# A change to a kernel

A Trainium2 kernel in Tile. Each change is traced through the code before it is run; then its result is given, and at the end why.

## The inputs

From the reference program:

~~~python
D_MODEL = 1024
BATCH = 1
SEQ = 512
DEPTH = 1
GRID_W = 64
CTX_LEN = 256
D_MIX = D_MODEL
HG_WIDTH = D_MIX // 2
HG_HEAD_DIM = 128
HG_HEADS = HG_WIDTH // HG_HEAD_DIM
ML_WIDTH = D_MIX - HG_WIDTH
ML_HEADS = 4
ML_V_DIM = ML_WIDTH // ML_HEADS
ML_QK_DIM = ML_V_DIM // 2
ML_QK_WIDTH = ML_HEADS * ML_QK_DIM
N_ML_GATES = 4 * ML_HEADS
IN_SIZES = (HG_WIDTH, HG_WIDTH, HG_WIDTH, HG_WIDTH, HG_WIDTH, ML_QK_WIDTH, ML_QK_WIDTH, ML_WIDTH, ML_WIDTH, N_ML_GATES)
D_IN = 5 * HG_WIDTH + 2 * ML_QK_WIDTH + 2 * ML_WIDTH + N_ML_GATES
CONV_K = 3
D_FF = 2816
CHUNK = 64
N_MOD = 9
EPS = 1e-6
kernel_name = 'hybrid_hgrn2_mlstm_macaron_dit_layer'
_first_inputs = setup_inputs
_narrow_inputs = setup_inputs
~~~

The reference program's inputs, by name, type and shape:

~~~text
x: float32 [1, 512, 1024]
c: float32 [1, 1024]
ctx: float32 [1, 256, 1024]
c_ctx: float32 [1024]
w_mod: float32 [1, 1024, 9216]
b_mod: float32 [1, 9216]
norm1_w: float32 [1, 1024]
ffn1_w1: float32 [1, 1024, 5632]
ffn1_w2: float32 [1, 2816, 1024]
norm2_w: float32 [1, 1024]
w_in: float32 [1, 1024, 4112]
ml_gate_b: float32 [1, 16]
ml_conv_w: float32 [1, 3, 3, 512]
ml_conv_b: float32 [1, 512]
hg_lb_logits: float32 [2, 2, 512]
hg_norm_w: float32 [1, 512]
ml_norm_w: float32 [1, 512]
w_out: float32 [1, 1024, 1024]
norm3_w: float32 [1, 1024]
ffn2_w1: float32 [1, 1024, 5632]
ffn2_w2: float32 [1, 2816, 1024]
final_norm_w: float32 [1024]
~~~

## The kernel

This version passes the check below. Parts that the changes do not touch are left out, as marked.

~~~python
from contextlib import ExitStack
import concourse.bass as bass
import concourse.tile as tile
from concourse import mybir
from concourse.masks import make_identity
F32 = mybir.dt.float32
F32R = mybir.dt.float32r
AF = mybir.ActivationFunctionType
ALU = mybir.AluOpType
P = 128
DM = 1024
KT = DM // P
NC_ = 256
NL = 512
NT = NC_ + NL
DFF = 2816
NJ = DFF // P
EPS = 1e-6
NMOD = 9
CST, NCST = [], 0
for _n, _w in (("nw", 32), ("bmod", 72), ("gb", 1), ("cw", 36), ("cbias", 4), ("hgw", 4), ("mlw", 4)):
    CST.append((_n, NCST, _w))
    NCST += _w
CTX, LAT, LAT_A, LAT_B = (0, NC_), (NC_, NL), (NC_, 256), (NC_ + 256, 256)
ONES = [(m, 1) for m in range(KT)]
FOUR = [(0, 4)] + [(m, 1) for m in range(4, KT)]
CTX_MODS = (0, 1, 2, 3, 4)
SHIFT_V = (5, 7)
ROOT_P = (2, 4, 6)
MIXER = ("iv1 ck0 mq0 vals0 ck1 rows0 cq1 cols0 iv0 vals1 cq0 pair0 pair0 pair0 pair1 prep0 prep0 fin4 scan0 "
         "pair1 scan0 prep1 state0 pair1 prep1 state0 prep2 scan1 scan1 state1 prep2 state1 prep3 scan2 fin0 "
         "fin5 scan2 prep3 gate0 fin1 state2 gate5 state2 scan3 gate1 scan3 gate7 state3 fin2 gate2 gate6 "
         "state3 gate4 fin3 gate3").split()
W_MK, W_MQ, W_MV, W_I, W_FF, W_FB, W_Q, W_G, W_O, W_N = 0, 2, 4, 8, 12, 16, 20, 24, 28, 32
class Engine:
    def __init__(self, builder, engine):
        self.builder, self.engine = builder, engine
    def __getattr__(self, name):
        f = getattr(self.engine, name)
        if not callable(f):
            return f
        def issue(*a, **kw):
            r = f(*a, **kw)
            if self.builder.ordered:
                self.builder.tc.keep_in_program_order(r)
            return r
        return issue
class Engines:
    def __init__(self, builder, nc):
        self.sync = nc.sync
        for n in ("tensor", "vector", "scalar", "gpsimd"):
            setattr(self, n, Engine(builder, getattr(nc, n)))
class Space1:
    def __init__(self, builder, pool):
        self.b, self.pool = builder, pool
        self.x = pool.tile([P, KT + 1, NT], F32, name="x")
    def tile(self, shape, dt, name=None, bufs=None):
        return self.pool.tile(shape, dt, name="six", bufs=8)
    half_tile = lambda self, shape: self.tile(shape, F32R)
    quad = lambda self, dt: self.pool.tile([P, DM], dt, name="four", bufs=5)
    pair = lambda self: self.pool.tile([P, DM], F32R, name="two", bufs=2)
    wide = lambda self: self.b.modp.tile([P, NT], F32, name="wm", bufs=2)
    sums = lambda self, j: [self.quad(F32) for _ in range(2)]
    rows = lambda self, j, i: self.x[:, 2 * ((j + 2) % 4) + i, :]
    up = lambda self, j: self.rows(j, 0).rearrange("p (h t) -> p h t", h=2)
    gate = lambda self, j: self.rows(j, 1)
    def last(self):
        t = self.pair()
        return t[:, :DM // 2], t[:, DM // 2:]
    def operands(self):
        ts = {i: [self.half_tile([P, 4, 384]) for _ in range(2)] for i in (1, 0, 2, 3)}
        self.T = [lambda q, t=ts[i]: tuple(x[:, q, :] for x in t) for i in range(4)]
        return [[ts[i]] for i in range(4)]
class Builder:
    ordered = False
    def __init__(self, tc, T, out):
        self.tc, self.T, self.out = tc, T, out
        self.nc = Engines(self, tc.nc)
    def split(self, hi, lo, src):
        nc = self.nc
        nc.scalar.activation(hi, src, AF.Copy)
        nc.vector.tensor_tensor(out=lo, in0=src, in1=hi.bitcast(F32), op=ALU.subtract)
# ... lines 83 to 91 stand in the diff
        nc.scalar.activation(sq, x, AF.Square)
        if lane not in S:
            S[lane] = sq
            return lambda: None
        eng = nc.gpsimd if lane == "p" else nc.vector
        return lambda: eng.tensor_tensor(out=S[lane], in0=S[lane], in1=sq, op=ALU.add)
    def rms_sum(self, accs, n):
        nc, nt = self.nc, n // P
        pss = self.aux.tile([P, 512], F32, name="aux")
        for i, acc in enumerate(accs):
            for t in range(nt):
                nc.tensor.matmul(pss[:, t:t + 1], lhsT=acc[:, t * P:(t + 1) * P], rhs=self.ones[:, 0:1],
                                 start=(i == 0 and t == 0), stop=(i == len(accs) - 1 and t == nt - 1))
        ms = self.small.tile([P, 8], F32, name="hms")[:, :nt]
        self.ts(ms, pss[:, :nt], 1.0 / DM, ALU.mult, EPS, ALU.add)
        return ms
    def rms_diag(self, ms):
        nt = ms.shape[1]
        r = self.small.tile([P, 8], F32, name="hr")[:, :nt]
        self.nc.gpsimd.tensor_tensor(out=r, in0=ms, in1=self.mhalf[:, :nt], op=ALU.pow)
        dg = self.wide("nm_x" if nt > 2 else "dg", nt * P)
        self.tt(dg.rearrange("p (t s) -> p t s", s=P), self.ident.rearrange("p (o s) -> p o s", o=1).broadcast_to([P, nt, P]),
                r.rearrange("p (t o) -> p t o", o=1).broadcast_to([P, nt, P]), ALU.mult)
        return dg
    def wide(self, name, n):
        return self.tmp.tile([P, 512 if name != "dg" else 256], F32, name=name, bufs=1 if name == "dg" else 2)[:, :n]
    def rms_spread(self, dg):
        R = self.aux.tile([P, 512], F32, name="aux")
        self.nc.tensor.matmul(R[:, :dg.shape[1]], lhsT=self.ones, rhs=dg, start=True, stop=True)
        return R
    def rpow(self, ss, n, f):
        ms = self.small.tile([P, 8], F32, name="hms")
        self.ts(ms[:, :n], ss, f, ALU.mult, EPS, ALU.add)
        r = self.small.tile([P, 8], F32, name="hr")
        self.nc.gpsimd.tensor_tensor(out=r[:, :n], in0=ms[:, :n], in1=self.mhalf[:, :n], op=ALU.pow)
        return r[:, :n]
    def seg_x(self, seg, k):
        lo, n = seg
        return self.xc[k][:, lo:lo + n] if lo < NC_ else self.x[k][:, lo - NC_:lo - NC_ + n]
    def seg_norm(self, seg, i, box, keep=None):
        lo, n = seg
        m = self.mod_c if lo < NC_ else self.mod_l
        x, c = (self.xcT, lo) if lo < NC_ else (self.xT, lo - NC_)
        def pair(k):
            R = box["R"]
            pairs = lambda name: self.wide(name, 512).rearrange("p (q t) -> p q t", q=2)
            t = pairs("nm_x")
            u = pairs("nm_y") if keep is None else keep[:, k:k + 2, c:c + n]
            hi, lo_ = self.xhT[:, k:k + 2, lo:lo + n], self.xlT[:, k:k + 2, lo:lo + n]
            self.tt(t, x[:, k:k + 2, c:c + n], R[:, :n].rearrange("p (o t) -> p o t", o=1).broadcast_to([P, 2, n]),
                    ALU.mult)
            for q in range(2):
                kw = dict(scale=m[:, i + 1, k + q:k + q + 1], bias=m[:, i, k + q:k + q + 1])
                self.nc.scalar.activation(hi[:, q], t[:, q], AF.Identity, **kw)
                self.nc.scalar.activation(u[:, q], t[:, q], AF.Identity, **kw)
            self.tt(lo_, u, hi.bitcast(F32), ALU.subtract)
        return [lambda k=k: pair(k) for k in range(0, KT, 2)]
    def tick(self):
        if self.todo:
            f = self.todo.pop(0)
# ... lines 152 to 156 left out
    def after(self, seg, S, then):
        box = {}
        n = seg[1]
        def sums():
            box["ms"] = self.rms_sum(list(S.values()), n)
        def diag():
            box["dg"] = self.rms_diag(box["ms"])
        def spread():
            box["R"] = self.rms_spread(box["dg"])
        more = then(box)
        self.todo += [None, lambda: (sums(), diag()), None, None, spread, *more]
    def mm_seg(self, tiles, seg, last=0):
        lo, n = seg
        def step(k, i):
            wh, wl, bank, c = tiles[i]
            ks = slice(k * P, (k + 1) * P)
            one = i and tiles[i - 1][2] is bank
            two = i + 1 < len(tiles) and tiles[i + 1][2] is bank
            self.gemm3(bank[:, c:c + n], wh[:, ks], wl[:, ks], self.xh[k][:, lo:lo + n], self.xl[k][:, lo:lo + n],
# ... lines 176 to 183 left out
    def mod_tile(self, i, k):
        nc = self.nc
        wm = self.modp.tile([P, DM], F32, name="wm", bufs=2)
        nc.sync.dma_start(out=wm, in_=self.T["w_mod"][i * KT + k])
        for which, dst in ((0, self.mod_l), (1, self.mod_c)):
            if which and i not in CTX_MODS:
                continue
            scr = self.modp.tile([P, DM], mybir.dt.bfloat16, name="mod_scr", bufs=1)
            nc.vector.tensor_tensor_reduce(out=scr, in0=wm, in1=self.cb[:, which, :], scale=1.0, scalar=0.0,
                                           op0=ALU.mult, op1=ALU.add, accum_out=dst[:, i, k:k + 1])
    def mod_finish(self, i, norm=None):
        nc = self.nc
        for which, dst in ((0, self.mod_l), (1, self.mod_c)):
            if which and i not in CTX_MODS:
                continue
            d = dst[:, i, :]
            nc.vector.tensor_tensor(out=d, in0=d, in1=self.bmod[:, i, :], op=ALU.add)
            if i in (1, 4, 7):
                nc.vector.scalar_tensor_tensor(out=d, in0=d, scalar=1.0, in1=self.nw[:, i // 3, :],
# ... lines 203 to 205 left out
    def load_w(self, src, spare=None):
        nc = self.nc
        raw = self.wp.tile([P, DM], F32, name="wraw", bufs=2)
        hi = spare() if spare else self.wp.tile([P, DM], F32R, name="whi")
        lo = spare() if spare else self.wp.tile([P, DM], F32R, name="wlo")
        nc.sync.dma_start(out=raw, in_=src)
        self.split(hi, lo, raw)
        return hi, lo
    def gemm3(self, dst, wh, wl, xh, xl, k, nk, start=None, stop=None):
        nc = self.nc
        s = (k == 0) if start is None else start
        e = (k == nk - 1) if stop is None else stop
        nc.tensor.matmul(dst, lhsT=wh, rhs=xh, start=s, stop=False)
        nc.tensor.matmul(dst, lhsT=wh, rhs=xl, start=False, stop=False)
        nc.tensor.matmul(dst, lhsT=wl, rhs=xh, start=False, stop=e)
    def up_half(self, w1, j, W, c0, T, space):
        nc, H = self.nc, DM // 2
        half = lambda w: (w[:, :H], w[:, H:])
        pair = lambda: (self.wp.tile([P, DM], F32R, name="whi"), self.wp.tile([P, DM], F32R, name="wlo"))
        u, g = (self.wp.tile([P, DM], F32, name="wraw", bufs=2) for _ in range(2))
        for i, raw in ((0, g), (1, u)):
            nc.sync.dma_start(out=raw, in_=w1[j, i])
# ... lines 228 to 237 left out
        yield
        ws = pair()
        self.split(*ws, s21)
        yield
        bank = lambda: self.ps.tile([P, 512], F32, name="mm")[:, :W]
        b, a = bank(), bank()
        def product(bank, w, at, x, start, stop):
            for q in range(4):
                ks = slice(at + q * P, at + (q + 1) * P)
                xh, xl = x(q)
                for i, (l, r) in enumerate(((w[0], xh), (w[0], xl), (w[1], xh))):
                    nc.tensor.matmul(bank, lhsT=l[:, ks], rhs=r, start=(start and q == 0 and i == 0),
                                     stop=(stop and q == 3 and i == 2), skip_group_check=True)
        block = lambda k0, c: lambda q: tuple(t[k0 + q][:, c:c + W] for t in (self.xh, self.xl))
# ... lines 252 to 255 left out
        nc.scalar.copy(out=p1, in_=b)
        product(a, wa, H, block(4, c0), True, True)
        self.tt(p1, a, p1, ALU.add)
        yield
        wr = pair()
        self.split(*wr, s34)
        yield
        product(b, ws, 0, T2, False, True)
        nc.scalar.copy(out=u2, in_=b)
        yield
        c = bank()
        product(c, ws, H, T1, True, True)
        yield
# ... lines 269 to 271 left out
        nc.scalar.copy(out=g2, in_=b)
        self.tt(g2, c, g2, ALU.add)
        yield
        product(b, wd, 0, T4, False, True)
        nc.scalar.activation(g1, b, AF.Silu, scale=-1.0)
        nc.scalar.activation(g2, g2, AF.Silu, scale=-1.0)
# ... lines 278 to 281 left out
        yield sg
# ... lines 283 to 304 left out
    def half_operands(self, x, W, T):
        b11, b12, b21, b22 = (x[:, k:k + 4, c:c + W] for k in (0, 4) for c in (0, W))
        t1, t2, t3, t4 = b11, b22, b12, b21
        def sums():
            self.tt(t1, b11, b12, ALU.subtract)
            self.tt(t3, b22, b12, ALU.subtract)
            self.tt(t2, b22, t1, ALU.add)
            self.tt(t4, t2, b21, ALU.subtract)
            self.ts(t2, t2, -1.0, ALU.mult)
        def part(i, t):
            for q, (hi, lo) in enumerate(T[i]):
                n = 4 // len(T[i])
                self.split(hi, lo, t[:, n * q:n * q + n])
        return [sums] + [lambda i=i, t=t: part(i, t) for i, t in ((1, t2), (0, t1), (2, t3), (3, t4))]
    def down(self, parts, seg, m0, width, pool, gate, S=None, final=None, off=0):
        nc = self.nc
        lo, w = seg
        banks = [pool.tile([P, 512], F32, name="aux" if pool is self.aux else "mm") for _ in range(width)]
        for q, (h, l, ah, al) in enumerate(parts):
            for m in range(m0, m0 + width):
                ms = slice(m * P, (m + 1) * P)
                self.gemm3(banks[m - m0][:, :w], h[:, ms], l[:, ms], ah[:, lo - off:lo - off + w],
                           al[:, lo - off:lo - off + w], q, len(parts))
        for m in range(m0, m0 + width):
            x = self.seg_x(seg, m)
            self.stt(x, banks[m - m0][:, :w], gate[:, m:m + 1], x, ALU.mult, ALU.add)
            if S is not None:
                self.todo_add()
                self.todo_add = self.sq_add(S, m, x, w)
                if final is not None:
                    nc.scalar.activation(x, x, AF.Copy, scale=final[:, m:m + 1])
# ... lines 336 to 338 left out
    def down_last(self, last, segs, then, **kw):
        for i, (seg, gate) in enumerate(segs):
            S = {}
# ... lines 342 to 347 left out
    def ffn1(self, space, first, more, hook, mods, ahead, then):
        nc, T = self.nc, self.T
# ... lines 350 to 352 left out
        def mm(part, half, k, joint=False):
            ws, pss = part
# ... lines 355 to 366 left out
        ps = [(ws, [bank(self.ps, "mm"), bank(self.ps, "mm"), bank(self.aux, "aux") if q else bank(self.ps, "mm")])
# ... lines 368 to 375 left out
        self.ordered = True
        for j, p in enumerate(ps):
            act(p, j, self.tmp.tile([P, NT], F32))
        self.ordered = False
# ... lines 380 to 383 left out
        for j in (2, 3):
# ... lines 385 to 390 left out
            if j == 2:
                ws = [self.load_w(w1[3, half]) for half in range(2)]
# ... lines 393 to 399 left out
        def load_h(g, q):
            k0 = 4 * g + 2 * q
            hi, lo = (space.half_tile([P, 2, NT]) for _ in range(2))
            for i in range(2):
                raw = space.quad(F32)[:, :NT]
# ... lines 405 to 423 left out
        segs = [(seg, m[:, 2, :]) for seg, m in ((LAT_A, self.mod_l), (LAT_B, self.mod_l), (CTX, self.mod_c))]
# ... lines 425 to 442 left out
        for i, (ah, al) in enumerate(group[5]):
            hi, lo = (space.quad(F32R) for _ in range(2))
# ... lines 445 to 449 left out
    def ffn2(self, w1, w2, gate, first, then, final, fast):
# ... lines 451 to 458 left out
        def mm(part, half, k):
            ws, pss = part
# ... lines 461 to 496 left out
        parts, turns, late = [], [], {}
# ... lines 498 to 531 left out
    def fast_operands(self, pool, first=4):
        nc = self.nc
        x = pool.tile([P, KT, NL], F32, name="s")
        low = pool.tile([P, 4, 4, 256], F32R, name="tl")
# ... lines 536 to 541 left out
        return dict(x=x, make=make, t=[part(i) for i in range(4)], pool=pool, first=first)
    def ffn_load(self, w1, j, spare=None):
        ws = [self.load_w(w1[j, 0]), self.load_w(w1[j, 1], spare)]
        return ws, [self.ps.tile([P, 512], F32, name="mm") for _ in range(2)]
    def proj(self, ids, ctx, spare=None):
        nc = self.nc
        psc = self.ps.tile([P, 512], F32, name="mm") if ctx else None
        res = []
        for q, i in enumerate(ids):
            wh, wl = self.load_w(self.T["wi"][i], None if q else spare)
            pl = self.ps.tile([P, 512], F32, name="mm")
# ... lines 553 to 562 left out
        banks = [self.ps.tile([P, 2, 256], F32, name="mm") for _ in range(3)]
# ... lines 564 to 577 left out
    def proj_vg(self, i, put, put_gates):
# ... lines 579 to 581 left out
        ws = []
        for kk in range(2):
            raw = self.wp.tile([P, 4, 256], F32, name="wraw", bufs=2)
            hi, lo = (self.mp.tile([P, 4, 272], F32R, name="d6") for _ in range(2))
# ... lines 586 to 590 left out
            o = self.ps.tile([P, 512], F32, name="mm")[:, :272]
# ... lines 592 to 599 left out
    def tt(self, out, a, b, op):
        self.nc.vector.tensor_tensor(out=out, in0=a, in1=b, op=op)
    def ts(self, out, a, s1, op0, s2=None, op1=None):
        kw = {"op1": op1} if op1 is not None else {}
        self.nc.vector.tensor_scalar(out=out, in0=a, scalar1=s1, scalar2=s2, op0=op0, **kw)
    def stt(self, out, a, s, b, op0, op1):
        self.nc.vector.scalar_tensor_tensor(out=out, in0=a, scalar=s, in1=b, op0=op0, op1=op1)
# ... lines 607 to 610 left out
        (pf, pb), pc = self.proj((W_FF + h, W_FB + h), True)
# ... lines 612 to 619 left out
        (pq,), _ = self.proj((W_Q + h,), False)
# ... lines 621 to 627 left out
    def hg_scan(self, h):
# ... lines 629 to 634 left out
        pd = self.aux.tile([P, 4, P], F32, name="aux")
# ... lines 636 to 640 left out
        for lv in range(7):
            m = 1 << lv
            nb = 64 // m
            pl = self.aux.tile([P, 4, P], F32, name="aux")
# ... lines 645 to 653 left out
            S = n
# ... lines 655 to 669 left out
    def hg_state(self, h):
# ... lines 671 to 675 left out
        for g in range(3):
            steps = [(i, d) for i in (2 * g, 2 * g + 1) if i < 5 for d in (0, 1)]
            pt = self.aux.tile([P, 4, P], F32, name="aux")
# ... lines 679 to 682 left out
            pk = self.aux.tile([P, 4, P], F32, name="aux")
# ... lines 684 to 693 left out
        po = self.aux.tile([P, 4, P], F32, name="aux")
# ... lines 695 to 708 left out
    def features(self, i, x, w):
        pt = self.aux.tile([P, 4, P], F32, name="aux")
# ... lines 711 to 717 left out
        nc.scalar.copy(out=pad[:, 1:9, 1:65], in_=pl.rearrange("p (y x) -> p y x", x=64))
# ... lines 719 to 734 left out
        nc.scalar.copy(out=pad[:, 1:NC_ + 1], in_=pc)
# ... lines 736 to 745 left out
    def ml_rows(self, gates):
        nc = self.nc
        pg, pgc = (self.aux.tile([P, 4, P], F32, name="aux") for _ in range(2))
        for t in range(6):
            nc.tensor.transpose(out=(pgc if t < 2 else pg)[:, t - 2 if t > 1 else t, :], in_=gates[:, t, :],
                                identity=self.ident)
        pg, pgc = (x.rearrange("p c t -> p (c t)") for x in (pg, pgc))
        R = 36
# ... lines 754 to 761 left out
        for dst, r0 in ((i_, 0), (f_, 64)):
# ... lines 763 to 770 left out
        nc.scalar.activation(y_, y_, AF.Exp, scale=-1.0)
# ... lines 772 to 812 left out
        self.dg = self.dram.tile([2, 4, NL], F32, name="dg")
# ... lines 814 to 818 left out
    def ml_cols(self, rT, eT):
# ... lines 820 to 822 left out
        for half in range(2):
            pt = self.aux.tile([P, 4, P], F32, name="aux")
# ... lines 825 to 828 left out
        pe = self.aux.tile([P, 4, P], F32, name="aux")
        for c in range(4):
            nc.tensor.transpose(out=pe[:, c, :], in_=eT[:, (2 + c) * P:(3 + c) * P], identity=self.ident)
        nc.scalar.copy(out=self.cE, in_=pe[:, :, :36])
    def ml_values(self, p):
# ... lines 834 to 836 left out
        if p:
            def put(b, bank):
                nc.scalar.copy(out=v[:, 2 * b:2 * b + 2, :, 0:128], in_=bank.rearrange("p t (h e) -> p t h e", e=128))
# ... lines 840 to 843 left out
        def put(t, x):
            nc.scalar.copy(out=v[:, t, :, 0:128], in_=x.rearrange("p (h e) -> p h e", e=128))
        def put_gates(t, x):
            nc.scalar.copy(out=self.gates[:, t, :].rearrange("p (q o) -> p q o", o=32)[:, :, 0:4],
                           in_=x.rearrange("p (q h) -> p q h", h=4))
        self.proj_vg(W_MV, put, put_gates)
    def ml_pair(self, p):
        nc, mp = self.nc, self.mp
        mk, mq, mv = self.mk[:, p, :], self.mq[:, p, :], self.mv[p]
        IW = mp.tile([P, 2, NT], F32, name="d6")
        for q in range(2):
            src = self.di[:, 2 * p + q, :].rearrange("(o d) t -> o d t", o=1)
            nc.sync.dma_start(out=IW[64 * q:64 * q + 64], in_=src.broadcast_to([64, 2, NT]))
        W = mp.tile([P, 2, 2, 4, P], F32, name="wt", bufs=1)
        src = self.dg[:, 2 * p:2 * p + 2, :].rearrange("(o d) h t -> o d (h t)", o=1)
        nc.sync.dma_start(out=W.rearrange("p d h c t -> p d (h c t)"), in_=src.broadcast_to([P, 2, 2 * NL]))
        for d in range(2):
            w = W[:, d].rearrange("p h c t -> p (h c) t")
            self.tt(w, w, self.pen[:, d, :].rearrange("p (o t) -> p o t", o=1).broadcast_to([P, 8, P]), ALU.add)
            for h in range(2):
                for c in range(4):
                    col = 32 * d + 2 * p + h
                    nc.scalar.activation(W[:, d, h, c, :], W[:, d, h, c, :], AF.Exp, scale=-1.0,
                                         bias=self.cA[:, 2 + c, col:col + 1])
        kt = mp.tile([P, 6, P], F32, name="d6")
        for t0, n in ((0, 4), (4, 2)):
            pt = self.aux.tile([P, 4, P], F32, name="aux")
            for q in range(n):
                nc.tensor.transpose(out=pt[:, q, :], in_=mk[:, (t0 + q) * P:(t0 + q + 1) * P], identity=self.ident)
            nc.scalar.copy(out=kt[:, t0:t0 + n, :], in_=pt[:, :n, :])
        if self.qi is None:
            self.qi = mp.tile([P, 2, 2, NL], F32, name="qi", bufs=1)
# ... lines 876 to 878 left out
        for h in range(2):
            r = slice(64 * h, 64 * h + 64)
            self.tt(qi[r, h], mq[r].rearrange("p (o t) -> p o t", o=1).broadcast_to([64, 2, NL]), IW[r, :, NC_:],
                    ALU.mult)
        yield
        order = ((0, 1, 2, 3, 4), (1, 0, 5, 4, 3))
        C, prev = {}, [None, None]
        for i in range(5):
            for d in range(2):
# ... lines 888 to 892 left out
                pk = self.aux.tile([P, 512], F32, name="aux")
# ... lines 894 to 897 left out
                if i == 0:
                    nc.scalar.copy(out=Cn, in_=pk[:, 0:129])
                else:
                    t = c * P + (P - 1 if d == 0 else 0)
                    self.stt(Cn, prev[d], IW[:, d, t:t + 1], pk[:, 0:129], ALU.mult, ALU.add)
# ... lines 903 to 905 left out
        yield
        hs = mp.tile([P, 4, 2, P], F32, name="hs", bufs=1)
        ssq = self.small.tile([P, 8], F32, name="hss")
        for h in range(2):
            r = slice(64 * h, 64 * h + 64)
            pq = self.aux.tile([P, 4, P], F32, name="aux")
# ... lines 912 to 916 left out
        for c in range(4):
            cs = slice(c * P, (c + 1) * P)
            for h in range(2):
                po = self.aux.tile([P, 2, 256], F32, name="aux")
# ... lines 921 to 926 left out
                self.stt(dv, po[:, :, 128:129], -1.0, em, ALU.mult, ALU.max)
# ... lines 928 to 930 left out
                nc.scalar.activation(x, po[:, 0, 0:128], AF.Copy, scale=dn[:, 0:1])
                self.stt(x, po[:, 1, 0:128], dn[:, 1:2], x, ALU.mult, ALU.add)
                nc.scalar.activation(po[:, 0, 0:128], x, AF.Square, accum_out=ssq[:, 2 * c + h:2 * c + h + 1])
# ... lines 934 to 940 left out
    def gate(self, h):
        nc = self.nc
        (pg,), _ = self.proj(((W_G + h) if h < 4 else (W_O + h - 4),), False)
        s = self.mp.tile([P, NL], F32, name="w2", bufs=self.W2)
# ... lines 945 to 952 left out
    def merged(self, h, i):
        k, lo = (2 * (h - 4) + i, 0) if h >= 4 else (h, NC_ + 256 * i)
        return self.xh[k][:, lo:lo + 256], self.xl[k][:, lo:lo + 256]
    def mixer_start(self, ws):
        bank = lambda: self.ps.tile([P, 512], F32, name="mm")
        bl = [bank() for _ in ws]
        for seg in (LAT_A, LAT_B):
            self.mm_seg([(*w, b, seg[0] - NC_) for w, b in zip(ws, bl)], seg)
        self.flush()
        return ws, bl, bank()
    def mixer(self, st, start):
        nc, tc, T = self.nc, self.tc, self.T
        self.mp = mp = st.enter_context(tc.tile_pool(name="mix", bufs=8))
        self.W2 = 3
        ct = lambda n, shape, dt=F32: mp.tile(shape, dt, name=n, bufs=1)
        self.hv = ct("hv", [P, 6, 512])
        self.mk = mp.tile([P, 2, NT], F32, name="d6")
        self.mq = mp.tile([P, 2, NL], F32, name="d6")
        self.mer = [ct(f"mer{h}", [P, NL]) for h in range(8)]
        self.mv, self.qi = {}, None
        spare = lambda: mp.tile([P, DM], F32R, name="d6")
        ws, bl, bc = start
        self.mm_seg([(*ws[0], bc, 0), (*ws[1], bc, 256)], CTX)
        ck_, ckc = bl, [bc[:, :NC_], bc[:, NC_:]]
        self.st, self.done, box = {}, {}, {}
        def mq(_):
# ... lines 979 to 982 left out
        def iv(q):
            def put(b, bank):
                nc.scalar.copy(out=self.hv[:, 2 * b:2 * b + 2, 256 * q:256 * q + 256], in_=bank)
            self.proj_v(W_I + 2 * q, put)
        def rows(_):
            box["r"] = self.ml_rows(self.gates)
        ops = dict(
            mq=mq, ck=ck, rows=rows, iv=iv,
            cq=lambda q: self.ml_conv_lat(box["q"][q], q, self.mq[:, q, :], 0.125),
            cols=lambda _: self.ml_cols(*box["r"]), vals=self.ml_values, gate=self.gate,
# ... lines 993 to 995 left out
        for x in MIXER:
            if x not in going:
                going[x] = ops[x[:-1]](int(x[-1]))
            if going[x] is not None:
                next(going[x], None)
    def w_out(self, gate, xs, keep):
        nc, T = self.nc, self.T
        ws = []
        for m in range(KT):
            it = iter([self.wo.tile([P, DM], F32R, name=f"wo{m}{x}") for x in "hl"] if m > 2 else [])
            ws.append(self.load_w(self.T["wo"][m], (lambda: next(it)) if m > 2 else None))
            if 3 <= m < 7:
                lo = 2 * (m - 3)
                nc.sync.dma_start(out=self.xT[:, lo:lo + 2, :], in_=xs[:, lo:lo + 2, :])
# ... lines 1010 to 1012 left out
        for i, seg in enumerate((LAT_A, LAT_B)):
            S = {}
            for ms in [(0, 1, 2, 3)] * (1 - i) + [(m,) for m in range(0 if i else 4, KT)]:
                banks = {m: self.ps.tile([P, 512], F32, name="mm") for m in ms}
                for hs in ((4, 5, 6, 7), (0, 1, 2, 3)):
                    for m in ms:
                        for h in hs:
                            hk = slice(h * P, (h + 1) * P)
                            self.gemm3(banks[m][:, :256], ws[m][0][:, hk], ws[m][1][:, hk], *self.merged(h, i), 0, 1,
                                       h == 4, h == 3)
                        self.tick()
                for m in ms:
                    x = self.seg_x(seg, m)
                    self.stt(x, banks[m][:, :256], gate[:, m:m + 1], x, ALU.mult, ALU.add)
                    self.sq_add(S, m, x, 256, "v" * KT)()
            self.after(seg, S, lambda box, seg=seg: self.seg_norm(seg, 6, box, keep))
        it = iter([self.wo.tile([P, DM], F32R, name=f"up{x}") for x in "hl"])
        ps = [self.ffn_load(T["f2w1"], 0), self.ffn_load(T["f2w1"], 1, lambda: next(it))]
        tiles = lambda c: [(*p[0][half], p[1][half], c) for p in ps for half in range(2)]
        self.mm_seg(tiles(0), LAT_A)
        self.flush()
        self.mm_seg(tiles(256), LAT_B, last=4)
        return ps
    def build(self):
        with ExitStack() as st:
            self._build(st)
    def _build(self, st):
        nc, tc, T = self.nc, self.tc, self.T
        pool = lambda name, bufs=1, **kw: st.enter_context(tc.tile_pool(name=name, bufs=bufs, **kw))
        const = pool("const")
        self.small = pool("small", 2)
        self.ps = pool("ps", 5, space=bass.MemoryType.PSUM)
        self.aux = pool("aux", 3, space=bass.MemoryType.PSUM)
        xp = pool("xp")
        self.wp = pool("wp", 3)
        self.dram = pool("dram", 1, space=bass.MemoryType.DRAM)
        ct = lambda n, shape, dt=F32: const.tile(shape, dt, name=n)
        ld = lambda n, shape, dt=F32: (lambda t: (nc.sync.dma_start(out=t, in_=T[n]), t)[1])(ct(n, shape, dt))
        self.ident = ct("ident", [P, P])
        make_identity(tc.nc, self.ident)
        self.ones = ct("ones", [P, P])
        nc.vector.memset(self.ones, 1.0)
        self.mhalf = ct("mhalf", [P, 8])
        nc.vector.memset(self.mhalf, -0.5)
        self.mod_l = ct("mod_l", [P, NMOD, KT])
        self.mod_c = ct("mod_c", [P, 5, KT])
        self.xhT = xp.tile([P, KT, NT], F32R, name="xh")
        self.xlT = xp.tile([P, KT, NT], F32R, name="xl")
        self.xh, self.xl = ([t[:, k, :] for k in range(KT)] for t in (self.xhT, self.xlT))
        self.todo = []
        self.todo_add = lambda: None
        xs = self.dram.tile([P, KT, NL], F32, name="xs")
        with ExitStack() as f1:
            p1 = lambda name, bufs=1, **kw: f1.enter_context(tc.tile_pool(name=name, bufs=bufs, **kw))
            space = self.space = Space1(self, p1("fp1"))
            modps = ExitStack()
            self.modp = modps.enter_context(tc.tile_pool(name="modp", bufs=1))
            xT = space.x
            self.tmp = space
            self.xT, self.xcT = xT[:, :KT, NC_:], xT[:, :KT, :NC_]
            xa = [xT[:, k, :] for k in range(KT)]
            self.x, self.xc = [t[:, NC_:] for t in xa], [t[:, :NC_] for t in xa]
            crow = [space.quad(F32) for _ in range(2)]
            ccol = self.modp.tile([P, KT, 2], F32, name="ccol")
# ... lines 1077 to 1210 stand in the diff
                lv = self.modp.tile([P, 7, P], F32, name="wm", bufs=2)
                nc.sync.dma_start(out=lv, in_=T["lvm"])
                nc.vector.tensor_copy(out=self.lvm, in_=lv)
                self.pen = ct("pen", [P, 2, P], mybir.dt.bfloat16)
                pen = self.modp.tile([P, 2, P], F32, name="wm", bufs=2)
                nc.sync.dma_start(out=pen, in_=T["pen"])
                nc.vector.tensor_copy(out=self.pen, in_=pen)
                lbl = ld("lbl", [P, 2, 8])
                self.lower_bounds(lbl, ct)
            left = [(i, k) for i in range(2, NMOD) for k in range(KT)]
            def hook(j):
                if j == 4:
                    late()
                if left:
                    i, k = left.pop(0)
                    was, self.ordered = self.ordered, True
                    self.mod_tile(i, k)
                    self.ordered = was
                    if k == KT - 1:
                        self.mod_finish(i)
            def mods():
                while left:
                    hook(NJ)
                modps.close()
                self.tmp = p1("tmp1", 2)
            box = {}
            def ahead():
                box["ws"] = [self.load_w(T["wi"][i]) for i in (W_MK, W_MK + 1)]
            def then(seg, b):
                lo, n = seg
                def spill():
                    nc.sync.dma_start(out=xs[:, :, lo - NC_:lo - NC_ + n], in_=self.xT[:, :, lo - NC_:lo - NC_ + n])
                return self.seg_norm(seg, 3, b) + ([spill] if lo >= NC_ else [])
            self.ffn1(space, first, more, hook, mods, ahead, then)
            start = self.mixer_start(box["ws"])
        with ExitStack() as mx:
            self.mixer(mx, start)
        with ExitStack() as f2:
            p2 = lambda name, bufs=1, **kw: f2.enter_context(tc.tile_pool(name=name, bufs=bufs, **kw))
            x2 = p2("x2")
            self.xT = x2.tile([P, KT, NL], F32, name="x")
            self.x = [self.xT[:, k, :] for k in range(KT)]
            self.tmp = p2("tmp2", 2)
            fast = self.fast_operands(p2("fast"))
            with tc.tile_pool(name="wo", bufs=1) as self.wo:
# ... lines 1256 to 1259 left out
            def then(seg, box):
                c, n = seg[0] - NC_, seg[1]
                def pair(k):
                    if k == 0 and c == 0:
                        fin.append(fast["pool"].tile([P, KT, NL], F32, name="s"))
                    o = fin[0][:, k:k + 2, c:c + n]
                    self.tt(o, self.xT[:, k:k + 2, c:c + n],
                            box["R"][:, :n].rearrange("p (o t) -> p o t", o=1).broadcast_to([P, 2, n]), ALU.mult)
                    nc.sync.dma_start(out=outv[:, k:k + 2, c:c + n], in_=o)
                return [lambda k=k: pair(k) for k in range(0, KT, 2)]
            self.ffn2(T["f2w1"], T["f2w2"], self.mod_l[:, 8, :], first, then, self.nw[:, 3, :], fast)
            self.flush()
    def lower_bounds(self, l, ct):
        nc = self.nc
        mx = ct("lb_mx", [P, 8])
        self.lb = ct("lb", [P, 2, 4])
        self.oml = ct("oml", [P, 2, 4])
        lb, om = (t.rearrange("p d h -> p (d h)") for t in (self.lb, self.oml))
        self.tt(mx, l[:, 0], l[:, 1], ALU.max)
        self.tt(l, l, mx.rearrange("p (o x) -> p o x", o=1).broadcast_to([P, 2, 8]), ALU.subtract)
# ... lines 1280 to 1283 left out
        self.ts(om, lb, -1.0, ALU.mult, 1.0, ALU.add)
def layout(inputs):
    import numpy as np
    g = {k: np.asarray(v) for k, v in inputs.items()}
    cols = lambda a: np.ascontiguousarray(a.reshape(-1, P).T)
    r = {}
    xa = np.concatenate([g["ctx"][0], g["x"][0]], 0)
    r["xT"] = xa.T.reshape(KT, P, NT)
    r["cc"] = np.concatenate([g["c"], g["c_ctx"][None]], 0)
    r["ccol"] = r["cc"].reshape(2, KT, P).transpose(2, 1, 0)
    r["w_shift"] = g["w_mod"][0][:, :DM].reshape(KT, P, KT, P).transpose(2, 1, 0, 3)
    r["w_mod"] = g["w_mod"][0].T.reshape(NMOD * KT, P, DM)
    r["bmod"] = g["b_mod"][0].reshape(NMOD, KT, P).transpose(2, 0, 1)
    r["nw"] = np.stack([cols(g["norm1_w"][0]), cols(g["norm2_w"][0]), cols(g["norm3_w"][0]),
                        cols(g["final_norm_w"])], 1)
    for f in (1, 2):
        r[f"f{f}w1"] = g[f"ffn{f}_w1"][0].reshape(KT, P, 2, NJ, P).transpose(3, 2, 1, 0, 4).reshape(NJ, 2, P, DM)
        r[f"f{f}w2"] = g[f"ffn{f}_w2"][0].reshape(NJ, P, DM)
    w2 = r.pop("f1w2")
    r["f1w2"] = w2[:20].reshape(5, 4, P, 4, 2, P).transpose(0, 3, 2, 4, 1, 5).reshape(5, 4, P, DM)
# ... lines 1304 to 1306 left out
    hq, hi, hg, ff, fb, mq, mk, mv, mo, gt = [int(v) for v in o[:10]]
    col = lambda a: a.reshape(KT, P, P).transpose(1, 0, 2).reshape(P, DM)
    wg = []
    gb = np.zeros((P, 1), w.dtype)
    for q, s in enumerate((0, 8, 4, 12)):
        wg.append(w[:, gt + s:gt + s + 4])
# ... lines 1313 to 1316 left out
    for c0 in (mv, mv + 256, hi, hi + 256):
        for half in range(2):
            tiles.append(w[512 * half:512 * half + 512, c0:c0 + 256].reshape(4, P, 256).transpose(1, 0, 2).reshape(P, DM))
# ... lines 1320 to 1325 left out
    r["cbias"] = cols(g["ml_conv_b"][0])
    r["hgw"] = cols(g["hg_norm_w"][0])
    r["mlw"] = cols(g["ml_norm_w"][0])
# ... lines 1329 to 1334 left out
    r["cst"] = np.concatenate([r.pop(n).reshape(P, w) for n, _, w in CST], 1)
    return {k: np.ascontiguousarray(v) for k, v in r.items()}
def kernel(**inputs):
# ... lines 1338 to 1341 left out
    T = {k: nc.dram_tensor(f"in_{k}", a.shape, mybir.dt.from_np(a.dtype), kind="ExternalInput").ap()
         for k, a in arrays.items()}
    out = nc.dram_tensor("out_0", (DM, NL), F32, kind="ExternalOutput").ap()
# ... lines 1345 to 1347 left out
    return r.results[0]["out_0"].T[None].copy()
~~~

## The check

Each version is built for the chip and then run in the instruction-level simulator with its race detector on. The run must end, and the outputs must be finite and agree with the reference within bounds. A version can fail by a data race, a semaphore race, a deadlock, NaN or inf, wrong values, a read of memory that it has not written, or a refusal by the build. The simulator fills memory that was never written with NaN and refuses most reads of bytes that still belong to an earlier tile. Tile gives a tile its slot at its first write; tiles of one tag take their slots in the order in which the code first writes them, while other ready work may be reordered; a deadlock over slots is found when the kernel is built.

## Change 1, to the kernel above

~~~diff
--- before.py
+++ after.py
@@ -83,9 +83,7 @@
     def sq_add(self, S, k, x, n, lanes="vpvpvpvl"):
         nc = self.nc
         lane = lanes[k]
-        if n > 512:
-            sq = self.tmp.tile([P, n], F32)
-        elif lane in S:
+        if lane in S:
             sq = self.tmp.tile([P, n], F32, name="nm_t", bufs=3)
         else:
             sq = self.tmp.tile([P, n], F32, name="rms_acc", bufs=4)
@@ -1077,134 +1075,148 @@
             for r in range(2):
                 nc.sync.dma_start(out=crow[r][0:1, :], in_=T["cc"][r:r + 1, :])
             nc.sync.dma_start(out=ccol, in_=T["ccol"])
-            for k in range(KT):
-                nc.sync.dma_start(out=xa[k], in_=T["xT"][k])
-            cst = ld("cst", [P, NCST])
+            cst = ct("cst", [P, NCST])
             self.cst = {n: cst[:, a:a + w] for n, a, w in CST}
             self.nw = self.cst["nw"].rearrange("p (i k) -> p i k", k=KT)
             self.bmod = self.cst["bmod"].rearrange("p (i k) -> p i k", k=KT)
             self.gb, self.cbias = self.cst["gb"], self.cst["cbias"]
             self.cw = self.cst["cw"].rearrange("p (g t) -> p g t", t=9)
             self.hgw, self.mlw = self.cst["hgw"], self.cst["mlw"]
-            self.ordered = True
-            nc.scalar.activation(ccol, ccol, AF.Silu)
             self.cb = self.modp.tile([P, 2, DM], F32, name="cb")
-            parts = [(r, q) for r in range(2) for q in range(2)]
-            pcs = [self.ps.tile([P, 512], F32, name="mm") for _ in parts]
-            for pc, (r, q) in zip(pcs, parts):
-                nc.tensor.matmul(pc, lhsT=self.ones[0:1, :], rhs=crow[r][0:1, q * 512:q * 512 + 512], start=True, stop=True)
-            S = {}
-            for k in range(KT):
-                self.sq_add(S, k, xa[k], NT, "vvvvvvlv")()
-                if k in (0, 1, 3, 5):
-                    r, q = parts[(k + 1) // 2]
-                    nc.scalar.activation(self.cb[:, r, q * 512:q * 512 + 512], pcs[2 * r + q], AF.Silu)
-            pc = self.ps.tile([P, 512], F32, name="mm")
-            for _ in range(3):
-                nc.tensor.matmul(pc, lhsT=self.ident, rhs=self.cb[:, 0, :512], start=True, stop=True)
-            b1 = ct("b1", [P, KT])
-            self.ts(b1, self.bmod[:, 1, :], 1.0, ALU.add)
             R = xT[:, KT, :]
-            a1, s1 = ct("a1", [P, KT, 2]), ct("s1", [P, KT, 2])
-            def mod_dot(w, c, dst):
-                scr = self.modp.tile([P, DM], mybir.dt.bfloat16, name="mod_scr", bufs=1)
-                nc.vector.tensor_tensor_reduce(out=scr, in0=w, in1=self.cb[:, c, :], scale=1.0, scalar=0.0,
-                                               op0=ALU.mult, op1=ALU.add, accum_out=dst)
-            wms, wss = {}, {}
+            a1, b1, s1 = ct("a1", [P, KT, 2]), ct("b1", [P, KT]), ct("s1", [P, KT, 2])
+            wms, wss, w = {}, {}, []
             def fetch(k):
                 wms[k] = self.modp.tile([P, DM], F32, name="wm", bufs=2) if k < 2 else self.tmp.tile([P, DM], F32)
                 nc.sync.dma_start(out=wms[k], in_=T["w_mod"][KT + k])
                 wss[k] = space.quad(F32)
-                nc.sync.dma_start(out=wss[k], in_=T["w_mod"][k] if k in SHIFT_V else T["w_shift"][k])
-            def shift(k):
-                ws = wss.pop(k)
-                if k in SHIFT_V:
-                    for c in range(2):
-                        mod_dot(ws, c, s1[:, k, c:c + 1])
-                    self.ts(s1[:, k, :], s1[:, k, :], self.bmod[:, 0, k:k + 1], ALU.add)
-                    return
-                pr = self.ps.tile([P, 512], F32, name="mm") if k < 2 else self.aux.tile([P, 512], F32, name="aux")
-                for q in range(KT):
-                    nc.tensor.matmul(pr[0:2, 0:P], lhsT=ccol[:, q, :], rhs=ws[:, q * P:(q + 1) * P],
-                                     start=(q == 0), stop=(q == KT - 1))
-                row = self.modp.tile([2, P], F32, name="row", bufs=2)
-                nc.scalar.copy(out=row, in_=pr[0:2, 0:P])
-                return row
-            def shift_cols(k, row):
-                if k in SHIFT_V:
-                    return
-                pt = self.ps.tile([P, 512], F32, name="mm") if k < 2 else self.aux.tile([P, 512], F32, name="aux")
-                nc.tensor.transpose(out=pt[:, 0:2], in_=row, identity=self.ident[0:2, 0:2])
-                nc.scalar.activation(s1[:, k, :], pt[:, 0:2], AF.Identity, bias=self.bmod[:, 0, k:k + 1])
-            def scale(k):
-                wm = wms.pop(k)
-                for c in range(2):
-                    mod_dot(wm, c, a1[:, k, c:c + 1])
-                self.ts(a1[:, k, :], a1[:, k, :], b1[:, k:k + 1], ALU.add, self.nw[:, 0, k:k + 1], ALU.mult)
-            def norm_seg(k, w):
-                lo, n = (LAT, CTX)[w]
-                hi, x = self.xh[k][:, lo:lo + n], xa[k][:, lo:lo + n]
-                kw = dict(scale=a1[:, k, w:w + 1], bias=s1[:, k, w:w + 1])
-                nc.scalar.activation(hi, x, AF.Identity, **kw)
-                nc.scalar.activation(x, x, AF.Identity, **kw)
-                self.tt(self.xl[k][:, lo:lo + n], x, hi.bitcast(F32), ALU.subtract)
-            def scaled(k):
-                (nc.gpsimd if k in ROOT_P else nc.vector).tensor_tensor(out=xa[k], in0=xa[k], in1=R, op=ALU.mult)
-            rows = {}
-            def more(k):
-                for q in ((1, 2) if k == 0 else (k + 2,)):
-                    if q >= KT:
-                        return
-                    if q > 1:
-                        if q + 2 < KT:
-                            fetch(q + 2)
-                        if q + 1 < KT:
-                            scaled(q + 1)
-                            scale(q + 1)
-                    yield lambda: rows.__setitem__(q, shift(q)) if q not in SHIFT_V else None
-                    yield lambda: (shift_cols(q, rows.get(q)), norm_seg(q, 0), norm_seg(q, 1),
-                                   shift(q + 1) if q + 1 in SHIFT_V else None)
+                nc.sync.dma_start(out=wss[k], in_=T["w_shift"][k])
             def w_raw(j, half):
                 raw = space.quad(F32) if j else self.wp.tile([P, DM], F32, name="wraw", bufs=2)
                 hi, lo = ([self.wp.tile([P, DM], F32R, name=n) for n in ("whi", "wlo")] if j + half < 2 else
                           [space.pair() for _ in range(2)])
                 nc.sync.dma_start(out=raw, in_=T["f1w1"][j, half])
-                return hi, lo, raw
-            w_hi = lambda w: nc.scalar.activation(w[0], w[2], AF.Copy)
-            w_lo = lambda w: self.tt(w[1], w[2], w[0].bitcast(F32), ALU.subtract)
+                w.append((hi, lo, raw))
+            def x_in(seg):
+                lo, n = seg
+                for k in range(KT):
+                    nc.sync.dma_start(out=xa[k][:, lo:lo + n], in_=T["xT"][k][:, lo:lo + n])
+            def w_hi(i):
+                nc.scalar.activation(w[i][0], w[i][2], AF.Copy)
+            def w_lo(i):
+                self.tt(w[i][1], w[i][2], w[i][0].bitcast(F32), ALU.subtract)
+            def dot(k, c):
+                scr = self.modp.tile([P, DM], mybir.dt.bfloat16, name="mod_scr", bufs=1)
+                nc.vector.tensor_tensor_reduce(out=scr, in0=wms[k], in1=self.cb[:, c, :], scale=1.0, scalar=0.0,
+                                               op0=ALU.mult, op1=ALU.add, accum_out=a1[:, k, c:c + 1])
+            def scale(k):
+                self.ts(a1[:, k, :], a1[:, k, :], b1[:, k:k + 1], ALU.add, self.nw[:, 0, k:k + 1], ALU.mult)
+            def shift(k):
+                pr = self.aux.tile([P, 512], F32, name="aux")
+                for q in range(KT):
+                    nc.tensor.matmul(pr[:, 0:2], lhsT=wss[k][:, q * P:(q + 1) * P], rhs=ccol[:, q, :],
+                                     start=(q == 0), stop=(q == KT - 1))
+                nc.scalar.activation(s1[:, k, :], pr[:, 0:2], AF.Identity, bias=self.bmod[:, 0, k:k + 1])
+            cols = lambda t, seg: t[:, seg[0]:seg[0] + seg[1]]
+            def root(k, i, r=None):
+                seg = (LAT, CTX)[i]
+                x = cols(xa[k], seg)
+                self.stt(x, x, a1[:, k, i:i + 1], cols(R, seg) if r is None else r, ALU.mult, ALU.mult)
+            def high(k, i):
+                nc.scalar.activation(cols(self.xh[k], (LAT, CTX)[i]), cols(xa[k], (LAT, CTX)[i]), AF.Identity,
+                                     bias=s1[:, k, i:i + 1])
+            def low(k, i):
+                seg = (LAT, CTX)[i]
+                self.stt(cols(self.xl[k], seg), cols(xa[k], seg), s1[:, k, i:i + 1],
+                         cols(self.xh[k], seg).bitcast(F32), ALU.add, ALU.subtract)
+            def whole(k):
+                for i, seg in enumerate((LAT, CTX)):
+                    x = cols(xa[k], seg)
+                    nc.scalar.activation(x, x, AF.Identity, bias=s1[:, k, i:i + 1])
+            x_in(LAT)
+            nc.sync.dma_start(out=cst, in_=T["cst"])
             fetch(0)
-            w = [w_raw(0, 0), w_raw(0, 1), w_raw(1, 0), w_raw(1, 1)]
+            w_raw(0, 0)
+            w_raw(0, 1)
+            x_in(CTX)
             fetch(1)
-            accs = list(S.values())[::-1]
-            mod_dot(wms[0], 0, a1[:, 0, 0:1])
-            ms = [self.rms_sum([a[:, lo:lo + n] for a in accs], n) for lo, n in (LAT, CTX)]
-            w_hi(w[0])
-            w_hi(w[1])
-            row = shift(0)
-            mod_dot(wms[0], 1, a1[:, 0, 1:2])
-            dg = [self.rms_diag(m) for m in ms]
-            self.ts(a1[:, 0, :], a1[:, 0, :], b1[:, 0:1], ALU.add, self.nw[:, 0, 0:1], ALU.mult)
-            pR = [self.rms_spread(d) for d in dg]
-            shift_cols(0, row)
-            w_lo(w[0])
-            segs = list(zip((LAT, CTX), pR))
-            for (lo, n), r in segs:
-                self.tt(xa[0][:, lo:lo + n], xa[0][:, lo:lo + n], r[:, :n], ALU.mult)
-            w_lo(w[1])
-            norm_seg(0, 0)
-            w_hi(w[2])
-            norm_seg(0, 1)
-            for (lo, n), r in segs:
-                nc.scalar.copy(out=R[:, lo:lo + n], in_=r[:, :n])
-            w_hi(w[3])
-            w_lo(w[2])
+            w_raw(1, 0)
+            w_raw(1, 1)
+            self.ordered = True
+            nc.scalar.activation(ccol, ccol, AF.Silu)
+            parts = [(r, q) for r in range(2) for q in range(2)]
+            pcs = [self.ps.tile([P, 512], F32, name="mm") for _ in parts]
+            for pc, (r, q) in zip(pcs, parts):
+                nc.tensor.matmul(pc, lhsT=self.ones[0:1, :], rhs=crow[r][0:1, q * 512:q * 512 + 512], start=True, stop=True)
+            SL, SC = {}, {}
+            for k in range(KT):
+                self.sq_add(SL, k, cols(xa[k], LAT), NL, "vvvvvvlv")()
+                if k in (2, 4, 5, 6):
+                    i = (2, 4, 5, 6).index(k)
+                    r, q = parts[i]
+                    nc.scalar.activation(self.cb[:, r, q * 512:q * 512 + 512], pcs[i], AF.Silu)
+            self.ts(b1, self.bmod[:, 1, :], 1.0, ALU.add)
+            ms = self.rms_sum(list(SL.values())[::-1], NL)
+            dg = self.rms_diag(ms)
+            shift(0)
+            dot(0, 0)
+            pl = self.rms_spread(dg)
+            w_hi(0)
+            scale(0)
+            root(0, 0, pl)
+            dot(0, 1)
+            scale(0)
+            high(0, 0)
+            nc.scalar.copy(out=cols(R, LAT), in_=pl)
+            low(0, 0)
+            w_lo(0)
+            w_hi(1)
+            w_lo(1)
+            for k in range(KT):
+                self.sq_add(SC, k, cols(xa[k], CTX), NC_, "vavbvcvd")()
+            ms = self.rms_sum(list(SC.values()), NC_)
+            dg = self.rms_diag(ms)
+            dot(1, 0)
+            pc = self.rms_spread(dg)
+            root(0, 1, pc[:, :NC_])
+            high(0, 1)
+            nc.scalar.copy(out=cols(R, CTX), in_=pc[:, :NC_])
+            dot(1, 1)
+            low(0, 1)
             scale(1)
-            self.tt(xa[1], xa[1], R, ALU.mult)
-            w_lo(w[3])
+            shift(1)
+            w_hi(2)
+            root(1, 0)
+            root(1, 1)
+            w_hi(3)
+            w_lo(2)
+            high(1, 0)
+            high(1, 1)
+            w_lo(3)
+            low(1, 0)
+            low(1, 1)
             fetch(2)
             fetch(3)
-            scaled(2)
-            scale(2)
+            whole(0)
+            def more(k):
+                q = k + 2
+                if q >= KT:
+                    if q == KT:
+                        whole(KT - 1)
+                    return
+                if q + 2 < KT:
+                    fetch(q + 2)
+                dot(q, 0)
+                dot(q, 1)
+                scale(q)
+                yield lambda: shift(q)
+                root(q, 0)
+                root(q, 1)
+                high(q, 0)
+                high(q, 1)
+                low(q, 0)
+                low(q, 1)
+                whole(q - 1)
             first = [[x[:2] for x in w[2 * q:2 * q + 2]] for q in range(2)]
             def late():
                 self.lvm = ct("lvm8", [P, 7, P], mybir.dt.uint8)
~~~

### Trace

1. Inventory, in diff order.
   - `sq_add`: the `n > 512` branch goes. Under `Space1`, every such tile has tag "six", 8 slots.
   - Loads: `xT` arrives as LAT and CTX halves, and `cst` is loaded between them. Tags touched include "wm" (2), "four" (5), "wraw" (2), "whi"/"wlo" (3) and "two" (2).
   - Sums of squares split into `SL` (512 columns) and `SC` (256), with `rms_sum`, `rms_diag` and `rms_spread` for each, on "aux" (3 banks).
   - `shift` now writes `pr[:, 0:2]` directly; `SHIFT_V` and the transposes go.
   - `dot`/`scale` act on `a1` [P, 8, 2]. `root`, `high`, `low` and `whole` replace `norm_seg` and `scaled`.
   - Block 0 and block 1 are handled inline; `more(k)` handles q = k + 2.

2. Loads and slots. "four" is first written by crow 0, crow 1, wss 0, wss 1, raw(1,0), raw(1,1). The sixth needs crow 0's slot, which frees after the broadcast matmuls. Those need only `ones` and crow, whose DMAs come first, so no cycle forms. wss 2 then needs crow 1, and wss 3 needs wss 0, read by `shift(0)`. For weights, `j + half < 2` holds for (0,0), (0,1) and (1,0), giving three "whi"/"wlo" pairs. Only (1,1) takes the two "two" slots. This fits.

3. Does "six" run out with five live `SC` accumulators? `SL` creates 8 tiles, with v and l as accumulators. `dg` is the ninth and takes a slot free after the sums. `SC` with "vavbvcvd" creates v, a, temp, b, temp, c, temp, d: five accumulators. The eighth of these is the seventeenth tile and needs at most the LAT `dg` slot, read by `rms_spread` earlier. The CTX `dg` needs one free slot: `SC`'s five accumulators leave three of the eight, and its temps are dead after their adds into v. `fetch(2)` and `fetch(3)` need later dead tiles. Each release stands before its request.

4. PSUM. "mm" holds four `pcs` in five slots. "aux" order is pss(LAT), pr(0), pl, pss(CTX), pc, pr(1). The fourth needs pss(LAT), read by `ts`; the fifth needs pr(0), read by its activation; the sixth needs pl, last read by the copy into `R`, which stands before `shift(1)`. In `rms_sum` the one start clears the bank's bits, and the other disjoint columns overwrite where their bits are clear, as the Trainium skill's PSUM page states. Closed.

5. `shift` arithmetic. `w_shift[k]` is laid out p, q, m. With `lhsT=wss[k][:, q*P:(q+1)*P]` (128×128) and `rhs=ccol[:, q, :]` (128×2), the result is [128, 2], summed over q = 0..7. The old code produced the 2×128 transpose and turned it back. The values agree, including k = 5 and 7.

6. Norm arithmetic. `root` gives x·a1·R. `high` gives hi = rounding of x + s1, and `low` gives (x + s1) − hi, which are the old quantities. `root(0, 0, pl)` has one PSUM input of 512 columns against 512, and `pc[:, :NC_]` is 256 against 256. Both are legal. `R` is copied from both banks before `root(1, ·)`. `whole` runs for 0 inline, then for q − 1 = 1..6 at k = 0..5, and for 7 at k = 6. Each block gets it once, after its `low`.

7. `more(k)`: k = 0 gives q = 2, k = 3 gives q = 5, k = 5 gives q = 7, k = 6 only calls `whole(7)`, and k = 7 does nothing. Within q, both dots precede `scale(q)`. The code after the yield reads `s1` from the yielded lambda; its consumer stands in left-out lines, so the interleaving there stays unjudged.

8. Who writes both columns of `a1[:, 0, :]` before `scale(0)`? The sequence is:
   `dot(0, 0)`, `pl = self.rms_spread(dg)`, `w_hi(0)`, `scale(0)`, `root(0, 0, pl)`, `dot(0, 1)`, `scale(0)`.
   `dot(0, 0)` has `accum_out=a1[:, 0, 0:1]`, so it writes column 0 only. `scale(0)` is `self.ts(a1[:, k, :], a1[:, k, :], b1[:, k:k + 1], ...)`, which reads and writes columns 0 and 1. `a1` is a fresh `ct` tile with no memset or DMA, and no earlier printed line writes it. The vector instructions are issued with `ordered` True, so `dot(0, 1)` cannot move above the first `scale(0)`. Column 1, 4 bytes on each of 128 partitions, is therefore read unwritten.

9. Are the final numbers harmed? The first `root(0, 0)` uses column 0, scaled once: correct. `dot(0, 1)` then replaces column 1, erasing the NaN the first scale made there. The second `scale(0)` scales column 1 once and column 0 a second time. Column 0 is not read afterwards: `root(0, 1)` takes `a1[:, 0, 1:2]`, and `high` and `low` use `s1`. So values are not wrong, and the NaN does not reach the output.

10. Does the old code close it? It had both `mod_dot(wms[0], ...)` calls before its one full-width `self.ts(a1[:, 0, :], ...)`. For k = 1, `dot(1, 0)` and `dot(1, 1)` both precede `scale(1)`. Only block 0's first `scale` lacks a writer.

11. Weighing. Slots, banks and the algebra close. The first `scale(0)` reads `a1[:, 0, 1]` before `dot(0, 1)` writes it, on every schedule. The check names a read of memory not written as a failure. The same instruction also yields a passing NaN, so a NaN report is the near alternative, and survival is possible only if a dead NaN is tolerated. The forecast is a read of never-written memory.

Verdict before the run: it reads memory that it has not written, or goes out of bounds (chance of passing: 8 in 100).

### Result

The version read memory that it had not written, or went out of bounds.

~~~text
RuntimeError: Attempt to read data for sbuf tensor a1_104 (id: 19) accessed memory that's partially uninitialized
~~~

## Trying a fix

Step 8 found it: `a1_104` in the message is the tile `a1`, and "partially uninitialized" is column 1 of `a1[:, 0, :]` at the first `scale(0)`. A repair can scale each column once, after its own `dot`; limiting the range also keeps the early `root(0, 0, pl)`.

~~~diff
--- before.py
+++ after.py
@@ -1110,6 +1110,6 @@
                 nc.vector.tensor_tensor_reduce(out=scr, in0=wms[k], in1=self.cb[:, c, :], scale=1.0, scalar=0.0,
                                                op0=ALU.mult, op1=ALU.add, accum_out=a1[:, k, c:c + 1])
-            def scale(k):
-                self.ts(a1[:, k, :], a1[:, k, :], b1[:, k:k + 1], ALU.add, self.nw[:, 0, k:k + 1], ALU.mult)
+            def scale(k, c=0, e=2):
+                self.ts(a1[:, k, c:e], a1[:, k, c:e], b1[:, k:k + 1], ALU.add, self.nw[:, 0, k:k + 1], ALU.mult)
             def shift(k):
                 pr = self.aux.tile([P, 512], F32, name="aux")
@@ -1163,8 +1163,8 @@
             pl = self.rms_spread(dg)
             w_hi(0)
-            scale(0)
+            scale(0, 0, 1)
             root(0, 0, pl)
             dot(0, 1)
-            scale(0)
+            scale(0, 1, 2)
             high(0, 0)
             nc.scalar.copy(out=cols(R, LAT), in_=pl)
~~~

Each column of `a1[:, 0, :]` is now written by its `dot` before the one `scale` that reads it, and blocks 1 to 7 keep the full-width call after both dots. No tile or instruction is added, so slots and banks stay as they were. What remains is a second fault hidden behind the first, most likely in how the left-out lines of `ffn1` consume `more(k)`, or whether they call it for k = 6. Passing is the likelier outcome. Chance of passing: 80 in 100.

The patched version passed the check.

The pass confirms the cause and shows no second fault behind it; the patched version was not run on a chip. The patch cures the fault: no unwritten column is read and no wait is added. It keeps the early `root(0, 0, pl)` and gives up nothing of the change. The printed code shows no other place to mend.

## Why change 1 failed

The deciding rule is the check's: no input byte of a VectorE instruction such as the one in `scale` may be read before it is written, even where a later write replaces the result. Before the change, both `mod_dot(wms[0], ...)` calls stood before the single full-width `self.ts` on block 0.

By the code, a chip would not be harmed by this fault (not run): `dot(0, 1)` overwrites the bad column before `root(0, 1)` reads it, and the twice-scaled column 0 is not read again.

The trace in hindsight. The forecast was right, by the real cause. Step 8 decided it, and step 9 correctly showed that the outputs do not depend on the bad bytes. One side statement is false. Step 1 puts "`rms_sum`, `rms_diag` and `rms_spread` for each, on "aux"", but `rms_diag` takes no "aux" bank: its tiles come from `self.small` and `self.wide`, in SBUF. Step 4's order of six banks leaves it out correctly. Step 7 left the handling of the yielded lambdas in `more` unjudged, as it rests on left-out lines. The pass of the patched version shows that this handling brings no fault in the check. The first result settles step 11's alternative of a NaN report: the read check fired first.

To carry over. When a paired computation is split so that one column is used early, compare the slice of every instruction between the two writers with the columns already written, even if the extra column is overwritten later.
